# A change to a kernel

A Trainium2 kernel in raw Bass. Each change is traced through the code before it is run; then its result is given, and at the end why.

## The inputs

From the reference program:

~~~python
D_MODEL = 1024
BATCH = 1
SEQ = 1024
DEPTH = 1
MLA_HEADS = 8
MLA_NOPE = 64
MLA_ROPE = 32
MLA_V = 64
MLA_Q_RANK = 256
MLA_KV_RANK = 128
ROPE_THETA = 10000.0
DIFF_HEADS = 4
DIFF_HEAD_DIM = 64
DIFF_V = 2 * DIFF_HEAD_DIM
T5_BUCKETS = 32
T5_MAX_DIST = 128
N_EXPERTS = 32
TOP_K = 4
D_EXPERT = 1024
SWIGLU_LIMIT = 7.0
SWIGLU_ALPHA = 1.702
Q_BLOCK = 128
EXPERT_BLOCK = 128
NORM_EPS = 1e-5
NEG_INF = -1e30
OFF_KV = MLA_Q_RANK
OFF_DQ = OFF_KV + MLA_KV_RANK + MLA_ROPE
OFF_DK = OFF_DQ + DIFF_HEADS * 2 * DIFF_HEAD_DIM
OFF_DV = OFF_DK + DIFF_HEADS * 2 * DIFF_HEAD_DIM
OFF_GATE = OFF_DV + DIFF_HEADS * DIFF_V
IN_TOTAL = OFF_GATE + 2 * D_MODEL
IN_SPLITS = (OFF_KV, OFF_DQ, OFF_DK, OFF_DV, OFF_GATE)
kernel_name = "hybrid_mla_diffattn_t5_moe"
_drawn_inputs = setup_inputs
def setup_inputs(seed: int = 0) -> dict:
    key = jax.random.key(seed)
    ks = jax.random.split(key, 24)
    f32 = jnp.float32
    def nrm(k, shape, scale):
        return jax.random.normal(k, shape, f32) * scale
    mla_q_out = MLA_HEADS * (MLA_NOPE + MLA_ROPE)
    mla_kv_out = MLA_HEADS * (MLA_NOPE + MLA_V)
    x = jax.random.normal(ks[0], (BATCH, SEQ, D_MODEL), f32)
    offset = jax.random.randint(ks[1], (BATCH, 1), 0, 4096, dtype=jnp.int32)
    positions = (offset + jnp.arange(SEQ, dtype=jnp.int32)[None, :]).astype(jnp.int32)
    return {
        "x": x,
        "positions": positions,
        "norm_mix": 1.0 + nrm(ks[2], (DEPTH, D_MODEL), 0.02),
        "w_in": nrm(ks[3], (DEPTH, D_MODEL, IN_TOTAL), D_MODEL ** -0.5),
        "mla_q_norm": 1.0 + nrm(ks[4], (DEPTH, MLA_Q_RANK), 0.02),
        "w_q_b": nrm(ks[5], (DEPTH, MLA_Q_RANK, mla_q_out), MLA_Q_RANK ** -0.5),
        "mla_kv_norm": 1.0 + nrm(ks[6], (DEPTH, MLA_KV_RANK), 0.02),
        "w_kv_b": nrm(ks[7], (DEPTH, MLA_KV_RANK, mla_kv_out), MLA_KV_RANK ** -0.5),
        "diff_lambda": nrm(ks[8], (DEPTH, 4, DIFF_HEAD_DIM), 0.1),
        "diff_subln": 1.0 + nrm(ks[9], (DEPTH, DIFF_V), 0.02),
        "rel_bias": nrm(ks[10], (T5_BUCKETS, DIFF_HEADS), 0.5),
        "w_up_mla": nrm(ks[11], (DEPTH, MLA_HEADS * MLA_V, D_MODEL), (MLA_HEADS * MLA_V) ** -0.5),
        "w_up_diff": nrm(ks[12], (DEPTH, DIFF_HEADS * DIFF_V, D_MODEL), (DIFF_HEADS * DIFF_V) ** -0.5),
        "w_out": nrm(ks[13], (DEPTH, D_MODEL, D_MODEL), D_MODEL ** -0.5),
        "norm_ffn": 1.0 + nrm(ks[14], (DEPTH, D_MODEL), 0.02),
        "w_router": nrm(ks[15], (DEPTH, D_MODEL, N_EXPERTS), D_MODEL ** -0.5),
        "b_router": nrm(ks[16], (DEPTH, N_EXPERTS), 0.01),
        "w1": nrm(ks[17], (DEPTH, N_EXPERTS, D_MODEL, 2 * D_EXPERT), D_MODEL ** -0.5),
        "b1": nrm(ks[18], (DEPTH, N_EXPERTS, 2 * D_EXPERT), 0.02),
        "w2": nrm(ks[19], (DEPTH, N_EXPERTS, D_EXPERT, D_MODEL), D_EXPERT ** -0.5),
        "b2": nrm(ks[20], (DEPTH, N_EXPERTS, D_MODEL), 0.02),
        "norm_final": 1.0 + nrm(ks[21], (D_MODEL,), 0.02),
    }
def setup_inputs(seed=0):
    import zlib
    import numpy as np
    out = dict(_drawn_inputs(seed))
    spreads = {}
    factors = {'mla_q_norm': 4.626,
     'mla_kv_norm': 4.683,
     'b1': 16.43,
     'b2': 18.856,
     'norm_final': 20.755,
     'diff_subln': 16.491,
     'b_router': 3.928,
     'norm_ffn': 4.101}
    for name, (base, spread) in spreads.items():
        noise = np.random.default_rng([zlib.crc32(name.encode()), seed]).standard_normal(out[name].shape)
        drawn = base * np.exp(spread * noise) if base else spread * noise
        out[name] = __import__('jax').numpy.asarray(drawn.astype(out[name].dtype))
    for name, factor in factors.items():
        out[name] = (out[name] * factor).astype(out[name].dtype)
    return out
~~~

## The kernel

This version passes the check below. Parts that the changes do not touch are left out, as marked.

~~~python
from contextlib import ExitStack
import numpy as np
import concourse.bass as bass
from concourse import mybir
F32 = mybir.dt.float32
I32 = mybir.dt.int32
U32 = mybir.dt.uint32
ALU = mybir.AluOpType
ACT = mybir.ActivationFunctionType
AX = mybir.AxisListType.X
P = 128
SEQ = 1024
D = 1024
KT = D // P
TT = SEQ // P
HALF = 512
EPS = 1e-5
NEG = -1e30
MLA_HEADS, NOPE, ROPE, MLA_V = 8, 64, 32, 64
Q_RANK, KV_RANK = 256, 128
HEAD_QK = NOPE + ROPE
DIFF_HEADS, DIFF_DIM, DIFF_V = 4, 64, 128
# ... lines 23 to 32 left out
EXPERTS, TOP_K, D_EXP = 32, 4, 1024
FT = D_EXP // P
LIMIT, ALPHA = 7.0, 1.702
JOB = 256
JH = JOB // P
# ... lines 38 to 48 left out
R = 16384
RING_SLOT = 4096
# ... lines 51 to 86 left out
        self.x, self.positions, self.norm_mix, self.w_in = a["x"], a["positions"], a["norm_mix"], a["w_in"]
# ... lines 88 to 91 left out
        self.w1, self.b1, self.w2, self.b2, self.norm_final = a["w1"], a["b1"], a["w2"], a["b2"], a["norm_final"]
# ... lines 93 to 97 left out
        self.sem, self.count = sem, count
class Chain:
    def __init__(self, eng, sem, base=0):
        self.eng, self.sem, self.n = eng, sem, base
# ... lines 102 to 110 left out
def parts(g, scope, n, rows=8):
    g.parts = [scope.enter_context(g.nc.sbuf_tensor(f"parts{s}_{g.generation}", [P, rows * SEQ], mybir.dt.float32r)) for s in range(n)]
# ... lines 113 to 117 left out
    g.sem = lambda name: ctx.enter_context(nc.semaphore(name))
# ... lines 119 to 122 left out
    g.before = g.sb("before", [P, P])
# ... lines 124 to 136 left out
    g.job_expert, g.job_place, g.job_count = (g.sb(n, [P, JOBS + 2], I32) for n in ("job_expert", "job_place", "job_count"))
    g.entries, g.rows = g.sb("entries", [P, (JOBS + 2) * 2 * JH]), g.sb("rows", [P, 2 * JH], I32)
    g.w_in = [g.sem(f"w_in{s}") for s in range(RING_SLOTS)]
# ... lines 140 to 152 left out
def at(g, off, n):
    for tensor, start in zip(g.arena, SEGMENTS):
        if start <= off and off + n <= start + tensor.shape[1]:
            return tensor[:, off - start:off - start + n]
    raise ValueError("a region lies across segments of the arena")
def tiled(g, off, a, n):
    return at(g, off, a * n).rearrange("p (a n) -> p a n", a=a)
def bank(g, b, n=1):
    return g.banks[:, b * HALF:(b + n) * HALF]
DV_EARLY = 3
def stage_front(g, io):
# ... lines 164 to 175 left out
        g.sem(n) for n in ("projected", "lat_out", "lat_sq", "lat_sum", "lat_root", "lat_done"))
    row_made, row_out, row_moved, row_flipped, bias_made, bias_masked = (
        g.sem(n) for n in ("row_made", "row_out", "row_moved", "row_flipped", "bias_made", "bias_masked"))
    g.row_made, g.row_out = row_made, row_out
    value_made, value_out, angles, trig, steps = (
        g.sem(n) for n in ("value_made", "value_out", "angles", "trig", "latent_steps"))
# ... lines 182 to 188 left out
    rows = g.rope
# ... lines 190 to 198 left out
    toeplitz = nc.dram_tensor("bias_by_distance", (DIFF_HEADS, 384), F32).ap()
    with nc.Block() as block:
        @block.sync
        def _(sp):
# ... lines 203 to 216 left out
            for h in range(DIFF_HEADS):
                src = bass.AP(tensor=toeplitz.tensor, offset=h * 384, ap=[[1, P], [1, 256]])
# ... lines 219 to 331 left out
        def _(dve):
# ... lines 333 to 363 left out
            def argument(quarter, out):
                chain.step(nc.vector.tensor_scalar(turns_i, angle, 1.0 / turn, quarter, ALU.mult, ALU.add))
                chain.step(nc.vector.tensor_copy(turns, turns_i))
                src = angle
                for part in (part1, part2, part3):
                    chain.step(nc.vector.scalar_tensor_tensor(out=out, in0=turns, scalar=-float(part), in1=src, op0=ALU.mult, op1=ALU.add))
                    src = out
# ... lines 371 to 447 left out
def make_pair_biases(g, dve):
# ... lines 449 to 455 left out
    with dve.Fori(0, TT) as i:
# ... lines 457 to 460 left out
        for h in range(DIFF_HEADS):
            chain.step(nc.vector.tensor_scalar(v.acc, v.mask, v.rel[:, h:h + 1], None, ALU.add))
            for b, least in enumerate(thresholds()):
                col = b * DIFF_HEADS + h
# ... lines 465 to 474 left out
        for to, step, col, n in ((0, NOPE, 0, NOPE), (2 * NOPE, ROPE, NOPE, ROPE),
                                 (2 * NOPE + 2 * ROPE, ROPE, NOPE + half, half),
                                 (2 * NOPE + 2 * ROPE + half, ROPE, NOPE, half)):
# ... lines 478 to 505 left out
def stage_mla(g, io):
# ... lines 507 to 509 left out
        g.sem(n) for n in ("side_made", "side_taken", "q_rotated", "rot_steps"))
# ... lines 511 to 529 left out
    with nc.Block() as block:
# ... lines 531 to 693 left out
        def _(act):
            def attend(general):
                end, late_before = key_range(general)
                def side(n):
# ... lines 698 to 705 left out
                    for j in range(2):
                        src = unit_bank(n)[j * NOPE:(j + 1) * NOPE]
# ... lines 708 to 743 left out
def unit_plan(general):
    ahead = 4 if general else 2
    fill = [([], []) for u in range(DIFF_STEPS)]
    if general:
        for u in range(24):
            ks = [(4 + u // 2, 4 * (u % 2) + k) for k in range(4)]
# ... lines 750 to 775 left out
def stage_diff(g, io):
# ... lines 777 to 787 left out
    first, second = slice(0, DIFF_DIM), slice(DIFF_DIM, P)
# ... lines 789 to 793 left out
    with nc.Block() as block:
# ... lines 795 to 801 left out
        def _(pool):
            def bring_biases(general):
# ... lines 804 to 806 left out
                with pool.Fori(0, DIFF_HEADS) as h:
                    for i in range(TT):
                        pool.wait_ge(scored, HALVES * h + (2 * i + 1))
                        pool.sem_inc(g.carried, 1)
                        pool.dma_start(pair_bias[:, i % 2, :].unsqueeze(1), io.pair_bias.rearrange("h (i p) k -> p h i k", p=P)[:, bass.ds(h + 1, 1), i, :]).then_inc(g.general_dma, 16)
                        pool.wait_ge(g.general_dma, DIFF_BIASES_IN + 16 * (TT * h + (i + 1)))
                        pool.sem_inc(g.carried, 1)
# ... lines 814 to 886 left out
        def _(dve):
# ... lines 888 to 894 left out
            nc.vector.tensor_scalar(g.lam[:, 5:6], g.lam[:, 4:5], -LAMBDA_INIT, None, ALU.add).then_inc(lam_steps, 1)
            dve.wait_ge(lam_steps, 3)
            nc.vector.tensor_copy(g.lam[:, 6:7], g.lam[:, 5:6]).then_inc(y_out, 2)
            def attend(general):
                end, late_before = key_range(general)
                ahead, fill, done = unit_plan(general)
                def low(n):
                    h, kind, c = unit_of(n, general)
                    cols, src = slice(c * HALF, (c + 1) * HALF), unit_bank(n, general)
                    dve.wait_ge(hi_made, n + 1)
                    if kind == KEY:
                        k0, k1 = k_c[h % 2]
                        nc.vector.tensor_tensor(k_low[h % 2][0][first, cols], src[first], k0[first, cols], ALU.subtract)
                        nc.vector.tensor_tensor(k_low[h % 2][1][second, cols], src[second], k1[second, cols], ALU.subtract).then_inc(lo_made, 1)
# ... lines 909 to 913 left out
                def row_max(u):
                    h, i = divmod(u, TT)
                    keys, near = (end(i) + 1) * P, 0 if general else max(0, i - 1) * P
                    for c in range(2):
# ... lines 918 to 920 left out
                        if general:
                            dve.wait_ge(g.general_dma, DIFF_BIASES_IN + 16 * (u + 1))
                            nc.vector.tensor_tensor(sc, sc, pair_bias[:, i % 2, :], ALU.add).then_inc(biased, 1)
                        else:
                            nc.vector.tensor_tensor(sc[:, near:keys], sc[:, near:keys],
                                                    bias_t[:, h, 2 * P - (keys - near):2 * P], ALU.add).then_inc(biased, 1)
                        dve.wait_ge(biased, s + 1)
                        nc.vector.reduce_max(neg_max[:, s % HALVES:s % HALVES + 1], sc[:, 0:keys], AX, negate=True).then_inc(max_known, 1)
                def combine(u):
# ... lines 930 to 937 left out
                    nc.vector.scalar_tensor_tensor(out=prob[:, s, 0:keys], in0=prob[:, s + 1, 0:keys], scalar=share[:, i:i + 1],
                                                   in1=prob[:, s, 0:keys], op0=ALU.mult, op1=ALU.add).then_inc(combined, 1)
# ... lines 940 to 970 left out
        def _(act):
            nc.scalar.activation(g.lam[:, 2:4], g.lam[:, 0:2], ACT.Exp).then_inc(lam_steps, 1)
            def attend(general):
                end, late_before = key_range(general)
                ahead, fill, done = unit_plan(general)
                def high(n):
                    h, kind, c = unit_of(n, general)
                    cols, src = slice(c * HALF, (c + 1) * HALF), unit_bank(n, general)
# ... lines 979 to 1001 left out
                def copy_early(u):
                    keys = min(HALF, (end(u % TT) + 1) * P)
                    act.wait_ge(turned0, u + 1)
                    nc.scalar.activation(prob_t[:, u % 2, 0:keys], bank(g, 4)[:, 0:keys], ACT.Copy).then_inc(pt_act, 1)
# ... lines 1006 to 1026 left out
def stage_merge(g, io):
# ... lines 1028 to 1033 left out
    made, gated, scaled, merged = (g.sem("merge_" + n) for n in ("made", "gated", "scaled", "merged"))
# ... lines 1035 to 1041 left out
    w_in = io.w_in.rearrange("(k p) n -> p k n", p=P)
    w_um, w_ud = (a.rearrange("(k p) n -> p k n", p=P) for a in (io.w_up_mla, io.w_up_diff))
    with nc.Block() as block:
        @block.sync
        def _(sp):
            def load(f, s):
                for dst, src, col in zip(w[s], (w_in, w_in, w_um, w_ud), (OFF_GATE, OFF_GATE + D, 0, 0)):
                    sp.dma_start(dst, src[:, :, bass.ds(f * P + col, P)]).then_inc(w_tile[s], 16)
            load(0, 0)
            load(1, 1)
            with sp.Fori(1, KT // 2) as i:
                for s in range(2):
                    sp.wait_ge(made, 4 * i + 2 * s)
                    load(2 * i + s, s)
            sp.wait_ge(made, 2 * KT)
            sp.dma_start(at(g, W_OUT, OUT_FIRST * D).rearrange("p (k n) -> p k n", n=D), out_weights(io)[:, 0:OUT_FIRST, :]).then_inc(g.w_out_in[0], 16)
        @block.tensor
        def _(pe):
            for n in range(16):
                a, h = divmod(n, 2)
                src = y_m if a < 4 else y_d
# ... lines 1063 to 1071 left out
            pe.sem_inc(made, 2)
            with pe.Fori(0, KT // 2) as i:
                for s in range(2):
                    pe.wait_ge(w_tile[s], 64 * i + 64)
                    halves = [slice(h * HALF, (h + 1) * HALF) for h in range(2)]
# ... lines 1077 to 1084 left out
                    for h, cols in enumerate(halves):
# ... lines 1086 to 1090 left out
                        last.then_inc(made, 1)
        @block.scalar
        def _(act):
# ... lines 1094 to 1102 left out
            for k in range(KT):
                nc.scalar.activation(h_hi[:, k, :], ht[:, k, :], ACT.Copy).then_inc(h_hi_ready, 1)
            def high(s, rounds):
                act.wait_ge(w_tile[s], 64 * rounds + 64)
                nc.scalar.activation(w_parts[:, s, 0], at(g, W_MERGE + 3072 * s, 2 * SEQ).rearrange("p (b k n) -> p b k n", b=2, k=KT),
                                     ACT.Copy).then_inc(w_hi_ready, 1)
            def gates(i, last):
                for s in range(2):
                    if not (last and s == 1):
                        act.wait_ge(made, 4 * i + 2 * s + 2)
                        high(1 - s, i + s)
                    for u in (2 * s, 2 * s + 1):
                        act.wait_ge(made, 4 * i + u + 3)
# ... lines 1116 to 1122 left out
        def _(dve):
            dve.sem_inc(merged, 2)
# ... lines 1125 to 1147 left out
            def merge(i, last):
                for s in range(2):
                    if not (last and s == 1):
                        low(2 * i + s + 1, 1 - s)
                    for h in range(2):
# ... lines 1153 to 1157 left out
                        nc.vector.tensor_tensor(out[:, bass.ds(2 * i + s, 1), h * HALF:(h + 1) * HALF], gate[:, 2 * h, :],
                                                gate[:, 2 * h + 1, :], ALU.add).then_inc(merged, 1)
# ... lines 1160 to 1180 left out
def stage_out(g, io):
# ... lines 1182 to 1187 left out
    made, added, squared, rooted, normed, turned, h2t_ready, scored, biased, chosen = (
        g.sem("out_" + n) for n in ("made", "added", "squared", "rooted", "normed", "turned", "h2t_ready", "scored", "biased", "chosen"))
# ... lines 1190 to 1218 left out
    before, perm = at(g, ORDER + 256, JOBS)[0:JOBS], at(g, ORDER + 320, JOBS)[0:JOBS]
    rank_of, key_of = at(g, ORDER + 384, 1)[0:JOBS], at(g, ORDER + 400, 1)[0:JOBS]
    code_of = at(g, ORDER + 448, P)[0:JOBS]
    with nc.Block() as block:
        @block.sync
        def _(sp):
# ... lines 1225 to 1238 left out
            for dst, src in ((at(g, B_IN + 2 * D_EXP, D)[0:EXPERTS], io.b2), (at(g, B_IN, 2 * D_EXP)[0:EXPERTS], io.b1)):
                sp.dma_start(dst, src).then_inc(g.bias_in, 16)
# ... lines 1241 to 1244 left out
        def _(pool):
# ... lines 1246 to 1278 left out
            pool.dma_start(first, io.lists[0:JOB, :].rearrange("(h p) c -> p h c", p=P)).then_inc(g.ent_in, 16)
            pool.wait_ge(g.ent_in, 16)
            nc.gpsimd.tensor_copy(g.rows[:, 0:JH], first.bitcast(I32)[:, :, 0]).then_inc(g.rows_known, 1)
# ... lines 1282 to 1284 left out
        def _(pe):
            def project(t):
# ... lines 1287 to 1294 left out
                last.then_inc(made, 1)
# ... lines 1296 to 1343 left out
            for t in range(TT):
# ... lines 1345 to 1351 left out
                if t == 6:
                    pe.wait_ge(keyed.sem, keyed.count + 1)
                    nc.tensor.transpose(bank(g, 3)[0:JOBS, 0:P], key, g.ident[:, :])
                    nc.tensor.transpose(bank(g, 3)[0:JOBS, P:2 * P], code, g.ident[:, :]).then_inc(counted, 1)
            pe.wait_ge(keyed.sem, keyed.count + 2)
            nc.tensor.matmul(bank(g, 0)[:, 0:JOBS], code_of, perm, start=True, stop=True).then_inc(counted, 1)
        @block.scalar
        def _(act):
# ... lines 1360 to 1375 left out
            nc.scalar.activation(gates_t, bank(g, 2, 2)[0:EXPERTS], ACT.Copy).then_inc(gates_out, 1)
            for t in range(TT):
                act.wait_ge(bias_made, t + 1)
                nc.scalar.activation(x2[:, t, :], bank(g, 4 + 2 * (t % 2), 2), ACT.Copy).then_inc(based, 1)
        @block.vector
        def _(dve):
            chain = g.chain = Chain(dve, chain_s)
            def add(t):
# ... lines 1384 to 1387 left out
                dve.wait_ge(made, t + 1)
                dve.wait_ge(x_in[s], 16 * (t // 2) + 16)
                nc.vector.tensor_tensor(x2[:, t, :], bank(g, 2 * s, 2), x[:, s, :], ALU.add).then_inc(added, 1)
# ... lines 1391 to 1394 left out
            def copy(t):
                dve.wait_ge(turned, t + 1)
                nc.vector.tensor_tensor(h2t[:, t % 2], bank(g, 4, 2).rearrange("p (k t) -> p k t", k=KT),
                                        g.gain_ffn[:, :].unsqueeze(2).broadcast_to([P, KT, P]), ALU.mult).then_inc(h2t_ready, 1)
            def choose(t):
                dve.wait_ge(scored, t + 1)
                nc.vector.tensor_tensor(logits[:, t, :], bank(g, 6)[:, 0:EXPERTS], b_r, ALU.add).then_inc(biased, 1)
# ... lines 1402 to 1406 left out
            def member_of(t):
# ... lines 1408 to 1415 left out
                nc.vector.tensor_tensor(earlier[:, t + 1, :], earlier[:, t, :], member[:, t, :], ALU.add).then_inc(ranked, 1)
# ... lines 1417 to 1496 left out
            nc.vector.scalar_tensor_tensor(out=code, in0=place_f, scalar=float(CODE), in1=code, op0=ALU.mult, op1=ALU.add).then_inc(keyed.sem, 1)
            dve.wait_ge(keyed.sem, keyed.count + 1)
            dve.wait_ge(bias_turned, 1)
            src = bank(g, 2)[:, :].rearrange("p (f e) -> p e f", e=EXPERTS)
            chain.step(nc.vector.tensor_copy(b1_t[:, :, 0:FT], src[:, :, 0:FT]))
            chain.step(nc.vector.tensor_scalar(b1_t[:, :, FT:], src[:, :, FT:], 1.0, None, ALU.add))
# ... lines 1503 to 1505 left out
            chain.step(nc.vector.tensor_scalar(before, key[0:JOBS], key_of, None, ALU.is_gt))
            chain.step(nc.vector.reduce_sum(rank_of, before, AX))
            nc.vector.tensor_scalar(perm, job_id[0:JOBS], rank_of, None, ALU.is_equal).then_inc(keyed.sem, 1)
            dve.wait_ge(counted, 3)
            chain.step(nc.vector.tensor_copy(code, bank(g, 0)[:, 0:JOBS]))
            chain.step(nc.vector.tensor_scalar(g.job_place[:, 0:JOBS], code, 1.0 / CODE, -0.5 * MOST / CODE, ALU.mult, ALU.add))
            chain.step(nc.vector.tensor_scalar(g.job_expert[:, 0:JOBS], code, 1.0 / (CODE * LIST // JOB),
                                               -0.5 * (1 - 1.0 * (CODE - MOST) * JOB / (CODE * LIST)), ALU.mult, ALU.add))
# ... lines 1514 to 1528 stand in the diff
        eng.dma_start(w2[slot - 4].unsqueeze(1), src[:, bass.ds(expert, 1), :, col:col + HALF]).then_inc(g.w_in[slot], 16)
FEW = 16
W1_PIECES, W2_PIECES = 16, 8
USES = W1_PIECES // 2 + W2_PIECES - 2
def gather_rows(g, io, pool, halves):
    xg = tiled(g, XG, JH, D)
    for h in range(JH):
        rows = P if h < halves else FEW
        pool.indirect_dma_start(out=xg[0:rows, h, :], out_offset=None, in_=io.h2,
                                in_offset=bass.IndirectOffsetOnAxis(ap=g.rows[0:rows, h:h + 1], axis=0),
                                bounds_check=ROWS - 1, oob_is_err=True).then_inc(g.gathered, 16)
class Closing:
    def __init__(self, g):
        self.x, self.y, self.gain = tiled(g, R, TT, D), tiled(g, R + TT * D, TT, D), at(g, XG, D)
# ... lines 1543 to 1546 left out
def stage_experts(g, io):
# ... lines 1548 to 1550 left out
    yg_free = g.sem("moe_yg_free")
    made, g_ready, l_ready, s_ready, gs_ready, act_ready = (
        g.sem("moe_" + n) for n in ("made", "g_ready", "l_ready", "s_ready", "gs_ready", "act_ready"))
    y_made, yg_dve, yg_act = (g.sem("moe_" + n) for n in ("y_made", "yg_dve", "yg_act"))
    act_hi_ready, act_lo_ready, w_hi_ready, w_lo_ready, piece_used = (
        g.sem("moe_" + n) for n in ("act_hi_ready", "act_lo_ready", "w_hi_ready", "w_lo_ready", "piece_used"))
    w1, w2 = weight_slots(g)
    xg, yg = tiled(g, XG, JH, D), tiled(g, YG, JH, D)
    xt, act_t = tiled(g, XT, KT, JOB), tiled(g, ACT_T, FT, JOB)
    glu, sig, lin = (tiled(g, EG + n * HALF, 2, JOB) for n in range(3))
    low_sums, low_added = at(g, EG, D)[0:P // 2], Since(g.row_made, 3)
    act_hi, act_lo, x_hi, x_lo = (g.parts[0][:, n * KT * JOB:(n + 1) * KT * JOB].rearrange("p (k t) -> p k t", k=KT) for n in range(4))
    PIECE = 2 * HALF
# ... lines 1564 to 1570 stand in the diff
    ent = g.entries[:, :].rearrange("p (n h c) -> p n h c", h=JH, c=2)
    b1_t = tiled(g, B1_T, EXPERTS, 2 * FT)
    rows_in, rows_out = (g.rows[:, JH * s:JH * (s + 1)] for s in range(2))
    weight = lambda n, h: g.entries[:, bass.ds(2 * JH * n + (2 * h + 1), 1)]
    entries = io.lists.rearrange("(n h p) c -> p n h c", p=P, h=JH)
    x2 = tiled(g, X2, TT, D)
    end = Closing(g)
    with nc.Block() as block:
        @block.sync
        def _(sp):
            sp.wait_ge(gathered, 32)
            for slot in (2, 3):
                load_weights(g, io, sp, 0, slot)
            sp.wait_ge(scattered, 16 * TT)
            for slot in (4, 5):
                load_weights(g, io, sp, 0, slot)
            total = sp.value_load(g.total[0:1, 0:1], min_val=EXPERTS, max_val=JOBS)
            with sp.Fori(1, JOBS) as n:
                with sp.If(total > n):
# ... lines 1590 to 1596 stand in the diff
                with sp.Else():
                    sp.nop()
            sp.wait_ge(x_turned, 4 * total + 4)
            sp.dma_start(end.gain, io.norm_final.partition_broadcast(P)).then_inc(end.gain_in, 16)
            sp.wait_ge(scattered, 32 * total + 16 * TT)
            for t in range(TT):
                sp.dma_start(end.x[:, t, :], io.acc[t * P:(t + 1) * P, :]).then_inc(end.rows_in[t // 2], 16)
            for t in range(TT):
                sp.wait_ge(end.normed, TT + t + 1)
# ... lines 1606 to 1608 left out
        def _(pool):
            def load_entries(n):
                place = pool.value_load(g.job_place[0:1, bass.ds(n, 1)], min_val=0, max_val=EXPERTS * LIST // JOB - 1)
                pool.dma_start(ent[:, bass.ds(n, 1)], entries[:, bass.ds(place, 1)]).then_inc(ent_in, 16)
            def find_rows(n, seen):
                nc.gpsimd.tensor_copy(rows_in, ent.bitcast(I32)[:, bass.ds(n, 1), :, 0]).then_inc(rows_known, 1)
                pool.wait_ge(rows_known, seen)
                pool.sem_inc(g.carried, 1)
            def scatter(halves):
                for h in range(JH):
                    rows = P if h < halves else FEW
# ... lines 1620 to 1622 left out
            def by_halves(n, step):
                count = pool.value_load(g.job_count[0:1, bass.ds(n, 1)], min_val=0, max_val=SEQ)
# ... lines 1625 to 1628 left out
            pool.sem_inc(yg_free, 1)
# ... lines 1630 to 1637 left out
            with pool.Fori(0, JOBS) as n:
                with pool.If(total > n):
# ... lines 1640 to 1644 left out
                    pool.wait_ge(yg_dve, 2 * n + 4)
                    pool.wait_ge(yg_act, 2 * n + 4)
                    nc.gpsimd.tensor_copy(rows_out, ent.bitcast(I32)[:, bass.ds(n, 1), :, 0]).then_inc(rows_known, 1)
                    pool.wait_ge(rows_known, 2 * n + 3)
                    pool.sem_inc(g.carried, 1)
                    by_halves(n, scatter)
                    pool.wait_ge(scattered, 32 * n + (16 * TT + 32))
                    pool.sem_inc(yg_free, 1)
                with pool.Else():
                    pool.nop()
            pool.wait_ge(ent_in, 16 * total + 32)
        @block.tensor
        def _(pe):
            def turn_x(halves):
                for k in range(KT):
                    for h in range(halves):
                        last = nc.tensor.transpose(bank(g, 4 + k // 2)[:, (k % 2) * JOB + h * P:(k % 2) * JOB + (h + 1) * P],
                                                   xg[:, h, k * P:(k + 1) * P], g.ident[:, :])
                    if k % 2 == 1:
                        last.then_inc(x_turned, 1)
# ... lines 1665 to 1671 stand in the diff
                for a in range(2):
                    p = 4 * c + 2 * s + a
                    pe.wait_ge(v_lo_ready.sem, W1_PIECES * n + (v_lo_ready.count + p + 1))
                    for k in range(KT):
                        for y, x in ((0, x_hi), (0, x_lo), (1, x_hi)):
                            last = nc.tensor.matmul(bank(g, 2 * (c % 2) + s)[:, a * JOB:(a + 1) * JOB], first_part[p][:, y, k, :], x[:, k, :],
                                                    start=(k == 0 and y == 0 and x is x_hi), stop=(k == KT - 1 and y == 1))
# ... lines 1679 to 1740 stand in the diff
            if p % 2 == 0:
                eng.wait_ge(slot_used.sem, USES * n + (slot_used.count + p // 2 + 1))
            else:
                eng.wait_ge(made, 8 * n + (p + 1) // 2)
        def second_free(eng, n, q):
            if q % 4 < 3:
                eng.wait_ge(slot_used.sem, USES * n + (slot_used.count + W1_PIECES // 2 + 3 * (q // 4) + q % 4 + 1))
            else:
                eng.wait_ge(y_made, 4 * n + (2 * (q // 4) + 2))
        @block.scalar
        def _(act):
            def take_x(n, wide):
# ... lines 1753 to 1761 left out
                for k in range(KT // 2, KT):
                    if k % 2 == 0:
                        act.wait_ge(x_turned, 4 * n + k // 2 + 1)
                    nc.scalar.activation(xt[:, k, 0:P], bank(g, 4 + k // 2)[:, (k % 2) * JOB:(k % 2) * JOB + P], ACT.Copy,
                                         scale=g.gain_ffn[:, k:k + 1]).then_inc(xt_act, 1)
            def high(n, q, wide):
                if q % 4 == 0:
                    act.wait_ge(g.w_in[4 + q // 4], 16 * n + 16)
                if wide and q < 4:
                    first_free(act, n, W1_PIECES + q - 4)
                if wide and q >= 4:
                    second_free(act, n, q - 4)
                if not wide and q >= 6:
# ... lines 1775 to 1782 stand in the diff
            def job(n, wide, count, next_count):
                def split(i):
                    if i < W1_PIECES:
                        first_high(n, i)
                    else:
                        high(n, i - W1_PIECES, True)
                w = JOB if wide else P
                if wide:
                    first_high(n, 3)
                for c in range(4):
# ... lines 1793 to 1800 left out
                    nc.scalar.activation(act_hi[:, 2 * c:2 * c + 2, 0:w], act_t[:, 2 * c:2 * c + 2, 0:w], ACT.Copy).then_inc(act_hi_ready, 1)
# ... lines 1802 to 1813 left out
                def next_high():
                    with act.If(next_count > P):
                        for p in range(3):
                            second_free(act, n, p + 4)
                            first_high(n + 1, p)
                    with act.Else():
                        act.nop()
                def whole(halves):
                    act.wait_ge(yg_free, n + 1)
                    for h in range(halves):
# ... lines 1824 to 1830 stand in the diff
                    whole(2)
                with act.Else():
                    act.wait_ge(y_made, 4 * n + 2)
                    nc.scalar.activation(low_sums[:, 0:HALF], bank(g, 1)[P // 2:P], ACT.Copy)
                    next_high()
                    whole(1)
                    act.wait_ge(y_made, 4 * n + 4)
                    nc.scalar.activation(low_sums[:, HALF:], bank(g, 3)[P // 2:P], ACT.Copy).then_inc(yg_act, 1)
            act.sem_inc(yg_act, 2)
# ... lines 1840 to 1843 left out
            total = act.value_load(g.total[0:1, 0:1], min_val=EXPERTS, max_val=JOBS)
            with act.Fori(0, JOBS) as n:
                with act.If(total > n):
                    count = act.value_load(g.job_count[0:1, bass.ds(n, 1)], min_val=0, max_val=SEQ)
                    next_count = act.value_load(g.job_count[0:1, bass.ds(n + 1, 1)], min_val=0, max_val=SEQ)
# ... lines 1849 to 1861 left out
        def _(dve):
            def take_x(n, wide):
# ... lines 1864 to 1872 left out
                for b in range(2):
                    dve.wait_ge(x_turned, 4 * n + b + 1)
                    nc.vector.tensor_tensor(xt[:, 2 * b:2 * b + 2, 0:P], bank(g, 4 + b).rearrange("p (k t) -> p k t", k=2)[:, :, 0:P],
                                            g.gain_ffn[:, 2 * b:2 * b + 2].unsqueeze(2).broadcast_to([P, 2, P]), ALU.mult).then_inc(xt_dve, 1)
# ... lines 1877 to 1880 left out
            def first_low(n, p):
                dve.wait_ge(v_hi_ready.sem, W1_PIECES * n + (v_hi_ready.count + p + 1))
                nc.vector.tensor_tensor(first_part[p][:, 1], first_of(p), first_part[p][:, 0], ALU.subtract).then_inc(v_lo_ready.sem, 1)
            def job(n, wide, count, next_count, expert):
# ... lines 1885 to 1892 left out
                for c in range(4):
# ... lines 1894 to 1896 left out
                    for s, (dst, ready, limit) in enumerate(((glu, g_ready, LIMIT), (lin, l_ready, LIMIT + 1.0))):
                        dve.wait_ge(made, 8 * n + 2 * c + s + 1)
                        for a in range(2):
                            nc.vector.tensor_scalar(dst[:, a, 0:w], bank(g, 2 * (c % 2) + s)[:, a * JOB:a * JOB + w],
                                                    b1_t[:, bass.ds(expert, 1), s * FT + 2 * c + a], limit, ALU.add, ALU.min).then_inc(ready, 1)
# ... lines 1902 to 1910 left out
                    fs = slice(2 * c, 2 * c + 2)
                    def low_act(out, cols):
                        dve.wait_ge(act_hi_ready, 4 * n + c + 1)
                        return nc.vector.tensor_tensor(out, act_t[:, fs, cols], act_hi[:, fs, cols], ALU.subtract)
                    if wide:
                        with dve.If(count > MID):
                            low_act(act_lo[:, fs, 0:JOB], slice(0, JOB)).then_inc(act_lo_ready, 1)
                        with dve.Else():
# ... lines 1919 to 1925 stand in the diff
                if wide:
                    with dve.If(next_count > P):
                        take_x(n + 1, True)
                    with dve.Else():
                        take_x(n + 1, False)
                else:
                    take_x(n + 1, False)
                for q in range(4 if wide else 6, 8):
                    low(n, q, wide)
                def next_low():
                    with dve.If(next_count > P):
# ... lines 1937 to 1940 left out
                def whole(halves):
                    dve.wait_ge(yg_free, n + 1)
                    for h in range(halves):
                        dve.wait_ge(y_made, 4 * n + (1 + h if wide else 2))
                        nc.vector.tensor_scalar(yg[:, h, 0:HALF], bank(g, h), weight(n, h), None, ALU.mult).then_inc(yg_dve, 1 if wide else 2)
                if wide:
                    with dve.If(count > MID):
                        whole(2)
                        dve.sem_inc(low_added.sem, 2)
                        next_low()
                    with dve.Else():
                        whole(1)
                        next_low()
                        dve.wait_ge(yg_act, 2 * n + 4)
                        upper = slice(0, P // 2)
                        for c in range(2):
                            last = nc.vector.tensor_tensor(low_sums[:, c * HALF:(c + 1) * HALF], low_sums[:, c * HALF:(c + 1) * HALF],
                                                           bank(g, 1 + 2 * c)[upper], ALU.add)
                        last.then_inc(low_added.sem, 1)
                        dve.wait_ge(low_added.sem, 2 * n + (low_added.count + 1))
                        nc.vector.tensor_scalar(yg[upper, 1, :], low_sums, weight(n, 1)[upper], None, ALU.mult).then_inc(yg_dve, 1)
# ... lines 1962 to 1969 stand in the diff
            for p in range(1, 3):
                first_low(0, p)
            total = dve.value_load(g.total[0:1, 0:1], min_val=EXPERTS, max_val=JOBS)
            with dve.Fori(0, JOBS) as n:
                with dve.If(total > n):
                    expert = dve.value_load(g.job_expert[0:1, bass.ds(n, 1)], min_val=0, max_val=EXPERTS - 1)
                    count = dve.value_load(g.job_count[0:1, bass.ds(n, 1)], min_val=0, max_val=SEQ)
                    next_count = dve.value_load(g.job_count[0:1, bass.ds(n + 1, 1)], min_val=0, max_val=SEQ)
                    with dve.If(count > P):
                        job(n, True, count, next_count, expert)
                    with dve.Else():
                        job(n, False, count, next_count, expert)
                with dve.Else():
# ... lines 1983 to 2039 left out
~~~

## The check

Each version is built for the chip and then run in the instruction-level simulator with its race detector on. The run must end, and the outputs must be finite and agree with the reference within bounds. A version can fail by a data race, a semaphore race, a deadlock, NaN or inf, wrong values, a read of memory that it has not written, or a refusal by the build. The simulator fills memory that was never written with NaN and refuses most reads of bytes that still belong to an earlier tile. The race detector takes semaphore waits and drains, with what follows from them, as order. Queue order serves between TensorE's matmuls and transposes, except in the row-tile case below; on another engine it does not order a compute instruction's write after an earlier compute instruction's read, whatever the distance. It also counts as data races, when nothing orders them, two engines on one PSUM bank and 32-partition quadrant, reads included; two matmuls from different row tiles of one tiling mode into one bank and quadrant; and two Pool instructions in which different Q7 cores both read or both write the same 16 partitions, the cores being counted from each operand's start partition. A wait on an engine's compute instruction covers its earlier compute instructions. Most reads of SBUF or PSUM bytes last written under another tensor's name are refused, padding included.

## Change 1, to the kernel above

~~~diff
--- before.py
+++ after.py
@@ -1514,15 +1514,15 @@
             chain.step(nc.vector.tensor_copy(place_f, g.job_place[:, 0:JOBS]))
             chain.step(nc.vector.scalar_tensor_tensor(out=g.job_count[:, 0:JOBS], in0=place_f, scalar=-float(CODE), in1=code, op0=ALU.mult, op1=ALU.add))
 def weight_slots(g):
-    return ([at(g, R + c * RING_SLOT, RING_SLOT).rearrange("p (s k n) -> p s k n", s=2, k=KT) for c in range(4)],
+    return ([tiled(g, R + c * RING_SLOT, KT, HALF) for c in range(4)],
             [tiled(g, R + (4 + c) * RING_SLOT, FT, HALF) for c in range(2)])
 def load_weights(g, io, eng, expert, slot):
     w1, w2 = weight_slots(g)
     if slot < 4:
         src = io.w1.rearrange("e (k p) n -> p e k n", p=P)
-        for s in range(2):
-            col = s * D_EXP + slot * 2 * P
-            eng.dma_start(w1[slot][:, s].unsqueeze(1), src[:, bass.ds(expert, 1), :, col:col + 2 * P]).then_inc(g.w_in[slot], 16)
+        col = slot % 2 * D_EXP + slot // 2 * HALF
+        for ks in (slice(0, KT // 2), slice(KT // 2, KT)):
+            eng.dma_start(w1[slot][:, ks].unsqueeze(1), src[:, bass.ds(expert, 1), ks, col:col + HALF]).then_inc(g.w_in[slot], 16)
     else:
         src = io.w2.rearrange("e (k p) n -> p e k n", p=P)
         col = (slot - 4) * HALF
@@ -1564,7 +1564,8 @@
     slots = [g.parts[1][:, 2 * PIECE * s:2 * PIECE * (s + 1)] for s in range(4)]
     narrow_slots = slots + [g.parts[0][:, (2 + n) * KT * JOB:(3 + n) * KT * JOB] for n in range(2)]
     first_part = [slots[p % 4].rearrange("p (s k n) -> p s k n", s=2, k=KT) for p in range(W1_PIECES)]
-    first_of = lambda p: w1[p // 4][:, p // 2 % 2, :, p % 2 * P:(p % 2 + 1) * P]
+    w1_cols = lambda c, s, a: w1[2 * (c // 2) + s][:, :, (c % 2 * 2 + a) * P:(c % 2 * 2 + a + 1) * P]
+    first_of = lambda p: w1_cols(p // 4, p // 2 % 2, p % 2)
     second_part = lambda q, wide: (slots[q % 4] if wide else narrow_slots[q % 6]).rearrange("p (s f n) -> p s f n", s=2, f=2)
     piece_of = lambda q: w2[q // 4][:, 2 * (q % 4):2 * (q % 4) + 2, :]
     v_hi_ready, v_lo_ready, slot_used = Since(g.filled, 6), Since(g.shaped, 4), Since(g.row_out, 1)
@@ -1590,7 +1591,7 @@
                     expert = sp.value_load(g.job_expert[0:1, bass.ds(n, 1)], min_val=0, max_val=EXPERTS - 1)
                     for c in range(6):
                         if c < 4:
-                            sp.wait_ge(made, 8 * n + (2 * c - 6))
+                            sp.wait_ge(made, 8 * n + (4 * (c // 2) + c % 2 - 5))
                         else:
                             sp.wait_ge(w_lo_ready, 8 * n + (4 * c - 20))
                         load_weights(g, io, sp, expert, c)
@@ -1665,7 +1666,7 @@
             def first_narrow(n, c, s):
                 for a in range(2):
                     for k in range(KT):
-                        last = nc.tensor.matmul(bank(g, 2 * (c % 2) + s)[:, a * JOB:a * JOB + P], w1[c][:, s, k, a * P:(a + 1) * P],
+                        last = nc.tensor.matmul(bank(g, 2 * (c % 2) + s)[:, a * JOB:a * JOB + P], w1_cols(c, s, a)[:, k, :],
                                                 xt[:, k, 0:P], start=(k == 0), stop=(k == KT - 1))
                 last.then_inc(made, 1)
             def first_wide(n, c, s):
@@ -1679,62 +1680,76 @@
                     if a == 0:
                         last.then_inc(slot_used.sem, 1)
                 last.then_inc(made, 1)
-            def job(n, wide, count, next_count):
+            def job(n, wide, count):
                 pe.wait_ge(xt_dve, 2 * n + 2)
                 pe.wait_ge(xt_act, 4 * n + 4)
                 for c in range(4):
-                    pe.wait_ge(g.w_in[c], 32 * n + 32)
                     if c >= 2:
                         pe.wait_ge(act_ready, 4 * n + (c - 1))
                     for s in range(2):
+                        if c % 2 == 0:
+                            pe.wait_ge(g.w_in[c + s], 32 * n + 32)
                         if c < 2:
                             pe.wait_ge((yg_dve, yg_act)[c], 2 * n + (s + 1))
                         (first_wide if wide else first_narrow)(n, c, s)
                 pe.wait_ge(gathered, 32 * n + 64)
-                with pe.If(next_count > P):
-                    turn_x(2)
-                with pe.Else():
+                if wide:
+                    next_count = pe.value_load(g.job_count[0:1, bass.ds(n + 1, 1)], min_val=0, max_val=SEQ)
+                    with pe.If(next_count > P):
+                        turn_x(2)
+                    with pe.Else():
+                        turn_x(1)
+                else:
                     turn_x(1)
                 halves = 2 if wide else 1
                 if wide:
                     pe.sem_inc(piece_used, 2)
                 pe.wait_ge(act_lo_ready, 4 * n + 3)
+                def second(c, h, q, x, y):
+                    for a in range(2):
+                        f = 2 * (q % 4) + a
+                        last = nc.tensor.matmul(bank(g, 2 * c + h), x[:, f, h * P:(h + 1) * P], second_part(q, wide)[:, y, a, :],
+                                                start=(f == 0 and x is act_hi and y == 0), stop=(f == FT - 1 and x is act_hi and y == 1))
+                    return last
                 for c in range(2):
                     for q in range(4 * c, 4 * c + 4):
                         pe.wait_ge(w_lo_ready, 8 * n + (q + 1))
                         if q == 3:
                             pe.wait_ge(act_lo_ready, 4 * n + 4)
-                        def second(h, x, y):
-                            for a in range(2):
-                                f = 2 * (q % 4) + a
-                                last = nc.tensor.matmul(bank(g, 2 * c + h), x[:, f, h * P:(h + 1) * P], second_part(q, wide)[:, y, a, :],
-                                                        start=(f == 0 and x is act_hi and y == 0), stop=(f == FT - 1 and x is act_hi and y == 1))
-                            return last
+                        if not wide:
+                            if q % 4 == 3:
+                                with pe.If(count > P // 2):
+                                    for r in range(4 * c, 4 * c + 4):
+                                        second(c, 0, r, act_lo, 0)
+                            last = second(c, 0, q, act_hi, 0)
+                            if q == 3:
+                                last.then_inc(piece_used, 2)
+                            last = second(c, 0, q, act_hi, 1)
+                            if q % 4 == 3:
+                                last.then_inc(y_made, 2)
+                            continue
                         for h in range(halves):
-                            second(h, act_hi, 0)
+                            second(c, h, q, act_hi, 0)
                             if h == 0:
-                                second(h, act_lo, 0)
+                                second(c, h, q, act_lo, 0)
                             else:
                                 with pe.If(count > MID):
-                                    second(h, act_lo, 0)
-                            last = second(h, act_hi, 1)
+                                    second(c, h, q, act_lo, 0)
+                            last = second(c, h, q, act_hi, 1)
                             if q % 4 == 3:
-                                last.then_inc(y_made, 3 - halves)
-                            elif wide and h == 1:
+                                last.then_inc(y_made, 1)
+                            elif h == 1:
                                 last.then_inc(slot_used.sem, 1)
-                            elif not wide and q < 2:
-                                last.then_inc(piece_used, 1)
             pe.wait_ge(gathered, 32)
             turn_x(2)
             total = pe.value_load(g.total[0:1, 0:1], min_val=EXPERTS, max_val=JOBS)
             with nc.Fori(0, JOBS, engines=[mybir.EngineType.PE], hint_back_edge=True) as n:
                 with pe.If(total > n):
                     count = pe.value_load(g.job_count[0:1, bass.ds(n, 1)], min_val=0, max_val=SEQ)
-                    next_count = pe.value_load(g.job_count[0:1, bass.ds(n + 1, 1)], min_val=0, max_val=SEQ)
                     with pe.If(count > P):
-                        job(n, True, count, next_count)
+                        job(n, True, count)
                     with pe.Else():
-                        job(n, False, count, next_count)
+                        job(n, False, count)
                 with pe.Else():
                     pe.nop()
         def first_free(eng, n, p):
@@ -1775,8 +1790,8 @@
                     act.wait_ge(piece_used, 2 * n + (q - 5))
                 nc.scalar.activation(second_part(q, wide)[:, 0], piece_of(q), ACT.Copy).then_inc(w_hi_ready, 1)
             def first_high(n, p):
-                if p % 4 == 0:
-                    act.wait_ge(g.w_in[p // 4], 32 * n + 32)
+                if p % 8 in (0, 2):
+                    act.wait_ge(g.w_in[p // 8 * 2 + p % 8 // 2], 32 * n + 32)
                 if p >= 4:
                     first_free(act, n, p - 4)
                 nc.scalar.activation(first_part[p][:, 0], first_of(p), ACT.Copy).then_inc(v_hi_ready.sem, 1)
@@ -1824,7 +1839,12 @@
                         act.wait_ge(y_made, 4 * n + (3 + h if wide else 4))
                         nc.scalar.activation(yg[:, h, HALF:], bank(g, 2 + h), ACT.Copy, scale=weight(n, h)).then_inc(yg_act, 1 if wide else 2)
                 if not wide:
-                    whole(1)
+                    with act.If(count > P // 2):
+                        whole(1)
+                    with act.Else():
+                        for c in range(2):
+                            act.wait_ge(y_made, 4 * n + (2 * c + 2))
+                            nc.scalar.activation(low_sums[:, c * HALF:(c + 1) * HALF], bank(g, 2 * c)[P // 2:P], ACT.Copy).then_inc(yg_act, 1)
                     return
                 with act.If(count > MID):
                     next_high()
@@ -1919,7 +1939,10 @@
                             low_act(act_lo[:, fs, 0:P], slice(0, P))
                             low_act(act_hi[:, fs, MID:JOB], slice(P, MID)).then_inc(act_lo_ready, 1)
                     else:
-                        low_act(act_lo[:, fs, 0:P], slice(0, P)).then_inc(act_lo_ready, 1)
+                        with dve.If(count > P // 2):
+                            low_act(act_lo[:, fs, 0:P], slice(0, P)).then_inc(act_lo_ready, 1)
+                        with dve.Else():
+                            low_act(act_hi[:, fs, P // 2:P], slice(0, P // 2)).then_inc(act_lo_ready, 1)
                     if not wide and c < 3:
                         low(n, 2 * c, False)
                         low(n, 2 * c + 1, False)
@@ -1962,8 +1985,21 @@
                         dve.wait_ge(yg_dve, 2 * n + 4)
                         dve.sem_inc(low_added.sem, 1)
                 else:
-                    whole(1)
-                    dve.sem_inc(low_added.sem, 2)
+                    with dve.If(count > P // 2):
+                        whole(1)
+                        dve.sem_inc(low_added.sem, 2)
+                    with dve.Else():
+                        rows = slice(0, P // 2)
+                        dve.wait_ge(yg_act, 2 * n + 3)
+                        nc.vector.tensor_tensor(low_sums[:, 0:HALF], low_sums[:, 0:HALF], bank(g, 0)[rows], ALU.add).then_inc(yg_dve, 1)
+                        dve.wait_ge(yg_act, 2 * n + 4)
+                        nc.vector.tensor_tensor(low_sums[:, HALF:], low_sums[:, HALF:], bank(g, 2)[rows], ALU.add).then_inc(low_added.sem, 1)
+                        dve.wait_ge(yg_free, n + 1)
+                        dve.wait_ge(yg_dve, 2 * n + 3)
+                        dve.wait_ge(low_added.sem, 2 * n + (low_added.count + 1))
+                        nc.vector.tensor_scalar(yg[rows, 0, :], low_sums, weight(n, 0)[rows], None, ALU.mult).then_inc(yg_dve, 1)
+                        dve.wait_ge(yg_dve, 2 * n + 4)
+                        dve.sem_inc(low_added.sem, 1)
             dve.sem_inc(yg_dve, 2)
             first_low(0, 0)
             take_x(0, True)
~~~

### Trace

1. Hunks in the diff's order.
 - `weight_slots`/`load_weights`: slots 0-3 become [8, 512] tiles, one s and 512 columns each, filled by two DMAs split over k.
 - `w1_cols`, `first_of`: new addressing.
 - SP: new `made` threshold for reloading slots 0-3.
 - `first_narrow`: reads through `w1_cols`.
 - PE `job`: `w_in` waits per slot; `next_count` loaded only when wide; narrow always `turn_x(1)`; narrow second product reordered, with `piece_used` +2 at q=3 and low products under `count > 64`.
 - ACT `first_high`: waits at p%8 in (0, 2).
 - ACT narrow: at count ≤ 64, copies banks 0 and 2 [64:128] to `low_sums`.
 - DVE: at count ≤ 64, low activations go to `act_hi[..., 64:128]`.
 - DVE narrow tail: sums in `low_sums`, writes `yg[0:64, 0]`.

2. Layout. The old column was s·1024 + c·256 + a·128. The new slot is 2(c//2)+s, loaded from s·1024 + (c//2)·512, and read at (c%2·2+a)·128. For c=3, s=1, a=1: slot 3, 1024+512+384 = 1920; the old value is 1024+768+128 = 1920. For p=6 (c=1, s=1, a=0): slot 1, offset 256, as needed. Each slot still occupies 4096 words at `R + c * RING_SLOT`. DMA shapes are [128,1,4,512] on both sides, and two DMAs give 32 per load, matching `32 * n + 32`.

3. Is a slot reloaded too early? Slot 2h+s is last used by chunk 2h+1, part s. `made` is then 8(n-1)+2(2h+1)+s+1 = 8n+4h+s-5, exactly the new threshold. Slot 0: 8n-5; 1: 8n-4; 2: 8n-1; 3: 8n. In a wide job the readers are ACT and DVE, but PE's matmul waited `v_lo_ready` for that piece, which waited `v_hi_ready`. That orders both before the load.

4. Is new data awaited? PE at c=0 waits slots 0 and 1, at c=2 slots 2 and 3. ACT: p=0 waits slot 0, p=2 slot 1, p=8 slot 2, p=10 slot 3; p=3..7 and 11..15 lie in slots already awaited. `next_high` takes p=0..2 of job n+1: slot 1 needs `made` 8n+4, long past. For job 0, the loads of slots 0 and 1 are in left-out lines, but slots 2 and 3 follow here, so only the fill's place is unseen.

5. Narrow followed by wide? PE now never turns two halves after a narrow job. DVE's narrow path has `take_x(n + 1, False)`, and ACT's returns before any `next_high`. Ranking by `before` with `is_gt` fits descending counts. `x_turned` gains 4 either way. The suspicion closes.

6. PE narrow second product. c=0: q=0,1,2 each do hi×hi and hi×lo. At q=3, after `w_lo_ready` 8n+4 and `act_lo_ready` 4n+4, r=0..3 do low×hi if count > 64, then q=3 hi products. `start` falls on q=0, a=0, y=0; `stop` on q=3, a=1, y=1. c=1 repeats with r=4..7 in narrow slots 4, 5, 0, 1. Piece 6 overwrites slot 0 only after `piece_used` 2n+1, which now comes from a q=3 matmul issued after the r=0..3 reads. TensorE matmuls complete in program order, so pieces 0 and 1 are free.

7. Could delaying `piece_used` to q=3 close a cycle? q=3 needs pieces 0..3 and the fourth `act_lo_ready`. DVE does low 0..5 inside its c loop and 6, 7 after `take_x`, so DVE does not stand before q=3. ACT's placing of high 6 and 7 is in lines left out. If they stood before the c=3 `act_hi` copy there would be a cycle; DVE's printed order suggests they follow the loop. No printed line shows a cycle.

8. When are narrow slots 0-5 rewritten for job n+1? ACT reaches those writes after `y_made` 4n+4, waited in `whole(1)` and, in the new branch, at c=1 (4n+2·1+2). The last PE read is covered in both.

9. Stacked low part. ACT writes `act_hi[..., 0:128]` and increments `act_hi_ready`; DVE waits it in `low_act`, then writes columns 64:128 from `act_t[0:64] - act_hi[0:64]`. Shapes are [128,2,64] throughout and the two inputs start at partition 0. PE waits 4n+3 before f=0..5 and 4n+4 before f=6,7. PSUM rows 64..127 thus hold the low product and rows 0..63 the high one; their sum is the result. `act_lo` is not read at count ≤ 64.

10. `low_sums` overlays `glu` and `sig`. ACT writes it after `y_made` 4n+2, which follows `act_lo_ready` 4n+4, hence after the activations that used those buffers. ACT reads PSUM [64:128] and writes partitions 0..63, the same lane shift as the printed `bank(g, 1)[P // 2:P]` copy. Next job's `glu` write by DVE follows its own wait `yg_dve` 2n+4 on the last `low_sums` reader.

11. Counts entering job n: `yg_act` = `yg_dve` = 2n+2. ACT raises `yg_act` to 2n+3 (bank 0) and 2n+4 (bank 2). DVE waits 2n+3, adds bank 0, `yg_dve` 2n+3; waits 2n+4, adds bank 2, `low_added` +1; waits both sums and `yg_free`; scales into `yg`, `yg_dve` 2n+4; waits, `low_added` +1. Totals are 2, 2, 2, as in the other branches.

12. PSUM reuse by PE in job n+1. Bank 0 waits `yg_dve` 2n+3: DVE's bank 0 read, itself after ACT's. Bank 1 waits `yg_dve` 2n+4, which follows the DVE bank 2 read through `low_added`, and ACT's through `yg_act` 2n+4. Bank 2 comes later on PE's queue, so it is safe although its own wait is only `yg_act` 2n+3. During the tail, DVE reads quadrants 0,1 and ACT quadrants 2,3 of one bank, and PE fills another bank.

13. ACT and DVE now increment `yg_act`/`yg_dve` before `yg_free` n+1, so Pool may still be at its previous wait of 2n+2. Each semaphore has one incrementing engine with ordered increments, so 2n+2 is always reached by the previous job's increment; `made` runs ahead of SP's waits likewise. No second increment can satisfy it falsely.

14. `yg[64:128, 0]` is stale at count ≤ 64 but was written by an earlier job: job 0 is taken as wide and every `whole` covers h=0. The scatter sends those rows to padding entries. The scatter body is left out, but the printed wide branch with count ≤ `MID` leaves `yg[64:128, 1]` unwritten in the same way, and narrow jobs scatter 16 rows of h=1. Padding must therefore tolerate finite stale values.

15. Legality: `next_count` is loaded on PE inside the wide branch and used only there; `count` still exists on all three engines. DVE takes one PSUM input per instruction. The PE `If` without `Else` has a printed precedent under `MID`.

16. Weighing: no printed line yields a fault. The riskiest new access is PE's overwrite of bank 2 after DVE's late read, closed by the `yg_dve` 2n+4 wait before bank 1. Residual risks are the hidden ACT placing of high 6/7 and the hidden padding rules. The forecast is a pass.

Verdict before the run: it passes the check (chance of passing: 85 in 100).

### Result

The version passed the check. It also gave the right result on a Trainium2 chip.

## Why change 1 passed

A near version failed with a data race:

~~~text
RaceCondition: Single-core race (core 0)
WRITE(parts1_7) without proper synchronization with prior op READ(parts1_7) which is PE instruction #8820, but this WRITE is only synchronized with PE instructions through #8807.
Prior Instruction I-14432 :  PE Matmult out=[dt.float32@banks_set:[[4096, 128], [1, 512]]] in=[dt.float32r@parts1_7_set:[[8192, 128], [1, 512]], dt.float32r@parts0_7_set+2048:[[8192, 128], [1, 128]]] start_tensor_calc=False stop_tensor_calc=False tile_size=(128, 128) tile_position=(0, 0) 
[cut]
~~~

From that version to this one:

~~~diff
--- before.py
+++ after.py
@@ -1722,10 +1722,10 @@
                                     for r in range(4 * c, 4 * c + 4):
                                         second(c, 0, r, act_lo, 0)
-                            second(c, 0, q, act_hi, 0)
+                            last = second(c, 0, q, act_hi, 0)
+                            if q == 3:
+                                last.then_inc(piece_used, 2)
                             last = second(c, 0, q, act_hi, 1)
                             if q % 4 == 3:
                                 last.then_inc(y_made, 2)
-                                if c == 0:
-                                    pe.sem_inc(piece_used, 2)
                             continue
                         for h in range(halves):
~~~

Most fragile is the release of narrow slots 0 and 1. ACT writes pieces 6 and 7 there (`narrow_slots[q % 6]`) after `act.wait_ge(piece_used, 2 * n + (q - 5))`. The low products now read those slots late, at q == 3: `for r in range(4 * c, 4 * c + 4)`.

The near version released them with `pe.sem_inc(piece_used, 2)`, attached to no matmul. Its message names a PE read of `parts1_7` at offset 0, with the stationary operand at `parts0_7_set+2048`. Since KT*JOB = 2048, that operand is `act_lo` at f = 0, so the read is the r = 0, a = 0 low product. The unordered write is likely ACT's piece 6. The message credits order only through PE #8807, while the read is #8820.

This version puts `last.then_inc(piece_used, 2)` on the second q == 3 `act_hi`, y = 0 matmul, issued after all eight low matmuls. The deciding rule is on the PSUM page of the Trainium skill: a sequencer-only increment waits for dispatch, not completion, whereas an engine-attached one fires on completion. Matmuls complete in program order, and the check lets a wait cover earlier ones. Pieces 0 and 1 therefore have no pending reader. The y = 1 matmuls after the increment read piece 3.

The bare `pe.sem_inc(piece_used, 2)` left in the wide path guards no slot: ACT waits on `piece_used` only when not wide.

The trace in hindsight. Step 6 decided it: it placed `piece_used` on a q=3 matmul after the r=0..3 reads and used matmul completion order. It did not contrast this with a bare `sem_inc`, and step 16 ranked the bank 2 reuse as riskier, while the near run broke at the slot release.

Step 4 (initial fill), step 5 (descending job counts), step 7 (ACT's placing of pieces 6 and 7) and step 14 (padding entries, scatter body) rested on left-out lines or inference. The completed run excludes, for these inputs, the cycle feared in step 7. Correct values in the simulator and on the chip show that stale rows did no visible harm; they do not show how padding works.

To carry over. When TensorE reads are moved later than the release of their operand buffer, check that the release is attached to the last such read or to a matmul issued after it, or stands behind a covering wait or an explicit drain; a standalone `sem_inc` with neither before it does not cover them.
